# A change to a kernel

A Trainium2 kernel in raw Bass. Each change is traced through the code before it is run; then its result is given, and at the end why.

## The inputs

From the reference program:

~~~python
D_MODEL = 1024
BATCH = 1
SEQ = 256
DEPTH = 2
N_A_LAYERS = DEPTH // 2
N_B_LAYERS = DEPTH - N_A_LAYERS
POOL_WINDOWS = (2, 4, 8, 16)
N_POOL_GROUPS = len(POOL_WINDOWS)
POOL_GROUP = D_MODEL // N_POOL_GROUPS
HEAD_DIM = 64
N_HEADS = D_MODEL // HEAD_DIM
MOBA_BLOCK = 256
MOBA_TOPK = 3
Q_BLOCK = 128
NUM_BUCKETS = 32
MAX_DISTANCE = 128
D_FF = -(-8 * D_MODEL // (3 * 256)) * 256
EPS = 1e-6
DEPTH_2 = 1
CTX_LEN = 256
GRID_W = 64
HG_HEADS = 4
HG_DK = 128
HG_DV = 128
HG_KEY_WIDTH = HG_HEADS * HG_DK
HG_WIDTH = HG_HEADS * HG_DV
HG_CHUNK = 16
CM_CHUNK = 128
CM_GROUPS = 4
CM_WIDTH = 512
CM_GROUP_DIM = CM_WIDTH // CM_GROUPS
ROWS_PER_CHUNK = CM_CHUNK // GRID_W
SPLIT_IDX = (HG_KEY_WIDTH, 2 * HG_KEY_WIDTH, 3 * HG_KEY_WIDTH, 3 * HG_KEY_WIDTH + HG_WIDTH,
             3 * HG_KEY_WIDTH + 2 * HG_WIDTH, 3 * HG_KEY_WIDTH + 2 * HG_WIDTH + 2 * CM_WIDTH)
D_IN = 3 * HG_KEY_WIDTH + 2 * HG_WIDTH + 2 * CM_WIDTH + 2 * D_MODEL
N_EXPERTS = 64
TOP_K = 8
def setup_inputs(seed=0):
    out = dict(first_inputs(seed))
    for name, value in second_inputs(seed + 1).items():
        if name != "x":
            out[name + "_2"] = value
    return out
def setup_inputs(seed=0):
    import zlib
    import numpy as np
    out = dict(_drawn_inputs(seed))
    spreads = {}
    factors = {'ctx_2': 4.952,
     'c_ctx_2': 5.013,
     'g_post_ffn_2': 4.032,
     'lb_logits_2': 6.733,
     'g_hgrn_out_2': 2.775,
     'cm_ln_b_2': 5.651}
    for name, (base, spread) in spreads.items():
        noise = np.random.default_rng([zlib.crc32(name.encode()), seed]).standard_normal(out[name].shape)
        drawn = base * np.exp(spread * noise) if base else spread * noise
        out[name] = jnp.asarray(drawn.astype(out[name].dtype))
    for name, factor in factors.items():
        out[name] = (out[name] * factor).astype(out[name].dtype)
    return out
~~~

## The kernel

This version passes the check below. Parts that the changes do not touch are left out, as marked.

~~~python
import math
from contextlib import ExitStack, contextmanager
import numpy as np
import concourse.bass as bass
from concourse import mybir
P = 128
T = 256
NT = T // P
D = 1024
KD = D // P
D_FF = 2816
HID = 256
FFN_UNITS = D_FF // HID
EXPERTS = 64
MOE_UNITS = EXPERTS + 1
GROUPS = 8
HEADS = 16
# ... lines 18 to 21 left out
GLA_HEADS = 4
CHUNK = 16
CM = 512
# ... lines 25 to 37 left out
NFEAT = _at
# ... lines 39 to 51 left out
NCONST = _at
def constants():
# ... lines 54 to 66 left out
    levels = [inner]
# ... lines 68 to 80 left out
    causal = np.repeat((u <= t).astype(np.int32)[:, None, :], GLA_HEADS, axis=1).reshape(P, GLA_HEADS * P)
# ... lines 82 to 88 left out
class Pos:
# ... lines 90 to 94 left out
    def add(self, name, k=1):
        self.n[name] = self.n.get(name, 0) + k
    @contextmanager
    def loop(self, eng, times, per):
# ... lines 99 to 103 left out
        for name, v in self.n.items():
            d = v - start.get(name, 0)
            assert d == per.get(name, 0), (name, d)
            self.n[name] = v + d * (times - 1)
def program(nc, stream, x, ctx, feat, rows, consts, pool_c, causal_c, buckets_c, rel_bias, w_router, w_spatial, out):
    f32, f32r, i32 = mybir.dt.float32, mybir.dt.float32r, mybir.dt.int32
    ALU, ACT = mybir.AluOpType, mybir.ActivationFunctionType
    AXX = mybir.AxisListType.X
    es = ExitStack()
    with es:
        size = 207 * 1024
        es.enter_context(nc.sbuf_tensor("slab", [P, size // 4], f32))
        slab_at = nc.sbuf_base - size
        def place(start, *wanted):
            made = []
            for name, shape, *dt in wanted:
                n = 4 * int(np.prod(shape[1:]))
                assert start + n <= size, (name, start, n)
# ... lines 122 to 132 stand in the diff
            phase, ("a_hi", [P, NT, HID], f32r), ("a_lo", [P, NT, HID], f32r), ("a_tok", [P, NT, HID]),
            ("sg", [P, NT, HID]))
        pool_m, pool_s, oneh, rb, rv, _ = place(
            unit_end, ("pool_m", [P, 4 * T + 4 * P]), ("pool_s", [P, D]), ("oneh", [BUCKETS, 384]),
            ("rb", [BUCKETS, HEADS]), ("rv", [HEADS, 384]))
        q_even, q_odd, kT, v_tok, pt0, pt1, pr_odd, mx, rs, rr, att_end = place(
            phase, ("q_even", [P, KD, T]), ("q_odd", [P, KD, T]), ("kT", [P, KD, T]), ("v_tok", [P, NT, D]),
            ("pt0", [P, 4, T]), ("pt1", [P, 4, P]), ("pr_odd", [P, 12 * P]), ("mx", [P, 2, 8]), ("rs", [P, 2, 8]),
            ("rr", [P, 8]))
        h2_hi, h2_lo, _ = place(att_end, ("h2_hi", [P, KD, T], f32r), ("h2_lo", [P, KD, T], f32r))
        ada_out, end = place(att_end, ("ada_out", [4, 6 * D]))
        bias, _ = place(size - 4 * HEADS * T, ("bias", [P, HEADS, T]))
        assert end <= size - 4 * HEADS * T
        fin_g, _ = place(unit_end, ("fin_g", [P, D]))
        tail = (size - 4 * (2 * 512 + 2 * D + NT * MOE_UNITS) - 64) // 32 * 32
        s0, gt1, gt2, comb, _ = place(
            tail, ("s0", [P, 2, 512]), ("gt1", [P, D]), ("gt2", [P, D]), ("comb", [P, NT, MOE_UNITS]))
        lb, oml, lbend = place(phase, ("lb", [P, 2, 512]), ("oml", [P, 2, 512]))
        zk, zf, zv, zq, ex, ki_at = place(
            lbend, ("zk", [P, 2, NT, 512]), ("zf", [P, 2, NT, 512]), ("zv", [P, 2, NT, 512]),
            ("zq", [P, 2, NT, 512]), ("ex", [P, 4, GLA_HEADS, P]))
# ... lines 154 to 172 stand in the diff
            ("gsc", [P, NT, 8]), ("gm8", [P, NT, 8]), ("gkeep", [P, NT, 8]), ("gkeep2", [P, NT, 8]),
            ("t64", [P, NT, EXPERTS]), ("wsum", [P, NT]))
        ps = es.enter_context(nc.psum_tensor("ps", [P, 8, 512], f32))
        scratch = nc.dram_tensor("bias_scratch", (HEADS, P, 384), f32, kind="Internal").ap()
        def const(name, rows_=P):
            a, b = CONST[name]
            return cst[0:rows_, a:b]
        def vec(name):
            a, b = FEAT[name]
            return ft[:, a:b]
        ident = const("ident")
# ... lines 184 to 190 left out
        def sem(name):
            assert name not in names
            names.add(name)
            return es.enter_context(nc.semaphore(name))
        loaded = [sem(f"loaded{i}") for i in range(RAW // 2)]
        hi_ready, lo_ready, piece_used = sem("hi_ready"), sem("lo_ready"), sem("piece_used")
        g_free = sem("g_free")
        x_ready, rms_ready, xn_ready = sem("x_ready"), sem("rms_ready"), sem("xn_ready")
        t_done, h_hi, h_lo = sem("t_done"), sem("h_hi"), sem("h_lo")
        silu_ready, act_ready, act_t, act_hi = sem("silu_ready"), sem("act_ready"), sem("act_t"), sem("act_hi")
        dve_step, act_step = sem("dve_step"), sem("act_step")
        in_x, in_first, in_second, in_fin, in_gate, in_ctx, in_merge, in_router = (
            sem("in_x"), sem("in_first"), sem("in_second"), sem("in_fin"), sem("in_gate"), sem("in_ctx"), sem("in_merge"), sem("in_router"))
        bias_mm, bias_rows, bias_out, bias_in = sem("bias_mm"), sem("bias_rows"), sem("bias_out"), sem("bias_in")
        q_zero = sem("q_zero")
        s_done, p_raw, p_exp, p_ready, pt_done, pt0_ready, pt1_ready, pv_done, o_hi, o_lo = (
            sem("s_done"), sem("p_raw"), sem("p_exp"), sem("p_ready"), sem("pt_done"), sem("pt0_ready"),
            sem("pt1_ready"), sem("pv_done"), sem("o_hi"), sem("o_lo"))
        lb_diff, lb_ready, pool_step = sem("lb_diff"), sem("lb_ready"), sem("pool_step")
        c_silu, ad_ready, ada_copied, mod_mm, gate_mm, mod_ready, gate_ready = (
            sem("c_silu"), sem("ad_ready"), sem("ada_copied"), sem("mod_mm"), sem("gate_mm"), sem("mod_ready"),
            sem("gate_ready"))
        gates_done = sem("gates_done")
        sig_ready, f_ready, log_ready, k_ready = (
            sem("sig_ready"), sem("f_ready"), sem("log_ready"), sem("k_ready"))
        flip_mm, flip_ready = sem("flip_mm"), sem("flip_ready")
        cx_r, cx_exp, cx_k, cx_s, cx_ready = sem("cx_r"), sem("cx_exp"), sem("cx_k"), sem("cx_s"), sem("cx_ready")
# ... lines 218 to 224 stand in the diff
        zero_ready, ats_zero = sem("zero_ready"), sem("ats_zero")
        r_w, r_mm, r_sig = sem("r_w"), sem("r_mm"), sem("r_sig")
        res_ready, stored = sem("res_ready"), sem("stored")
        XR_POOL, XR_FFN0, XR_WO, XR_FFN1, XR_FIN, XR_MIX = 2, 4, 6, 8, 10, 12
        LOADS = stream.shape[0]
# ... lines 230 to 233 left out
        def kc(d, t):
            return ex[:, 2 * d + t, :, :].rearrange("p h n -> p (h n)")
        block = es.enter_context(nc.Block())
        @block.sync
        def _(sp):
# ... lines 239 to 243 left out
            sp.dma_start(x_tok[:, :, :], x.rearrange("(t p) d -> p t d", p=P)).then_inc(in_x, 16)
            sp.dma_start(cst[:, :], consts).then_inc(in_first, 16)
            sp.dma_start(ft[:, :], feat).then_inc(in_first, 16)
# ... lines 247 to 258 left out
            sp.dma_start(out.rearrange("(t p) d -> p t d", p=P), x_tok[:, :, :]).then_inc(stored, 16)
            sp.wait_ge(stored, 16)
        @block.gpsimd
        def _(pool):
            def row(dst, name):
                a, b = ROWS[name]
                return pool.dma_start(dst, rows[0:1, a:b].partition_broadcast(P))
            nc.gpsimd.memset(eps[:, :], EPS).then_inc(zero_ready, 1)
            nc.gpsimd.memset(zero[:, :].bitcast(f32), 0.0).then_inc(zero_ready, 1)
            pool.wait_ge(in_first, 48)
            row(pool_s[:, :], "pool_scale").then_inc(in_second, 16)
            pool.dma_start(oneh[:, :], buckets_c).then_inc(in_second, 16)
            pool.dma_start(rb[:, :], rel_bias).then_inc(in_second, 16)
            pool.dma_start(causal[:, :, :].rearrange("p h k -> p (h k)"), causal_c).then_inc(in_second, 16)
# ... lines 273 to 275 left out
            shifted = bass.AP(tensor=scratch.tensor, offset=scratch.offset + P - 1,
                              ap=[[384 - 1, P], [P * 384, HEADS], [1, T]])
            pool.dma_start(bias[:, :, :], shifted).then_inc(bias_in, 16)
            pool.wait_ge(x_ready, XR_FFN0)
            nc.gpsimd.memset(q_even[DH:, :, :], 0.0).then_inc(q_zero, 1)
            nc.gpsimd.memset(q_odd[0:DH, :, :], 0.0).then_inc(q_zero, 1)
            pool.wait_ge(x_ready, XR_WO)
            row(fin_g[:, :], "final_norm").then_inc(in_fin, 16)
            pool.dma_start(ctx_tok[:, :, :], ctx.rearrange("(t p) d -> p t d", p=P)).then_inc(in_ctx, 16)
# ... lines 285 to 290 stand in the diff
            for g, dst in enumerate((gt1, gt2)):
                nc.gpsimd.tensor_tensor(dst[:, :], dst[:, :], gate_rows[:, g, :], ALU.add).then_inc(pool_step, 1)
                pool.wait_ge(pool_step, g + 1)
# ... lines 294 to 303 stand in the diff
        @block.tensor
        def _(pe):
            pos = Pos()
            def three(o, l_hi, l_lo, r_hi, r_lo, start, stop, shared=False):
                pe.matmul(o, l_hi, r_hi, start=start, stop=False, skip_group_check=shared)
# ... lines 309 to 313 left out
            def done(last):
                last.then_inc(piece_used, 1)
# ... lines 316 to 323 left out
            def chunk(hi, lo, kts=tuple(range(KD)), banks=None, waits=True):
                if banks is None:
                    free_fill()
                    b = pos.n.get("fill", 0) % 2
                    banks = (2 * b, 2 * b + 1)
                    pos.add("fill")
                for j in range(len(kts) // 2):
                    slot = piece()
                    for jj in range(2):
                        k = kts[2 * j + jj]
                        if waits:
                            wait_h(k)
                        for t in range(NT):
                            c = slice(jj * 512, (jj + 1) * 512)
                            last = three(ps[:, banks[t], :], hi[tok(k, t)], lo[tok(k, t)], w_hi[:, slot, c],
                                         w_lo[:, slot, c], k == kts[0], k == kts[-1])
                    done(last)
# ... lines 341 to 358 left out
            def norm_t(parts=1):
                for j in range(4):
                    for kk in range(2):
                        for t in range(NT):
                            if j % (4 // parts) == 0 and kk == 0:
                                pe.wait_ge(xn_ready, pos("xn", NT * (j * parts // 4) + t + 1))
# ... lines 365 to 426 left out
            pe.wait_ge(xn_ready, 2)
# ... lines 428 to 505 left out
            def modulation(c):
                if c:
                    pe.wait_ge(ada_copied, c)
                for k in range(KD):
                    if k % 2 == 0:
                        slot = piece()
                    cols = slice((k % 2) * 512, (k % 2 + 1) * 512)
# ... lines 513 to 538 left out
            for c in range(2):
                chunk(x_hi, x_lo, banks=(4 + c, 6 + c), waits=False)
# ... lines 541 to 568 left out
            for _ in range(2):
                chunk(x_hi, x_lo)
            pe.wait_ge(g_free, pos("fill"))
            pe.wait_ge(cx_ready, 2)
            for r, (src, at) in enumerate(((xn, 1), (zv, 1), (zq, 2))):
                if at == 2:
                    pe.wait_ge(silu_g, 1)
                for t in range(NT):
                    s_ = xn[:, t, 0:512] if r == 0 else src[:, 0, t, :]
                    last = pe.matmul(ps[:, 2 * r + 1 - t, :], const("flip"), s_, start=True, stop=True)
                last.then_inc(flip_mm, 1)
            pe.wait_ge(flip_ready, 3)
            for g in range(4):
                d, a = g // 2, g % 2
                if g:
                    pe.wait_ge(sc_end, g)
# ... lines 585 to 591 stand in the diff
                                     start=True, stop=True)
                last.then_inc(sc_e, 1)
                for h in range(GLA_HEADS):
                    c = slice(h * P, (h + 1) * P)
# ... lines 596 to 601 stand in the diff
                pe.wait_ge(sc_m, 9 * (g + 1))
                for h in range(GLA_HEADS):
                    c0 = h * P
                    last = pe.matmul(ps[:, 7, c0:c0 + P], ki[:, h, :], ex[:, 0, h, :], start=True, stop=True,
                                     skip_group_check=True)
                    for lev, half in enumerate((CHUNK, 2 * CHUNK, 4 * CHUNK), 1):
                        for s in range(0, P, 2 * half):
                            last = pe.matmul(ps[s:s + half, 7, c0 + s + half:c0 + s + 2 * half],
                                             ex[:, lev, h, s:s + half], ex[:, lev, h, s + half:s + 2 * half],
                                             start=True, stop=True, skip_group_check=True)
                last.then_inc(sc_at, 1)
                if a == 0:
                    pe.wait_ge(sc_kk, d + 1)
                    for h in range(GLA_HEADS):
                        c = slice(h * P, (h + 1) * P)
                        last = pe.matmul(ps[:, 3, c], kh[:, c], zv[:, d, 0, c], start=True, stop=True)
                    last.then_inc(sc_u, 1)
# ... lines 619 to 643 stand in the diff
                for g in range(GLA_HEADS):
# ... lines 645 to 650 stand in the diff
            for t in range(NT):
                for h in range(GLA_HEADS):
                    last = pe.transpose(ps[:, 4 + h // 2, (h % 2) * T + t * P:(h % 2) * T + (t + 1) * P],
                                        u_tok[:, t, h * P:(h + 1) * P], ident)
            last.then_inc(m_bt, 1)
            chunk(x_hi, x_lo)
            pos.add("h", 8)
            pe.wait_ge(m_blo, 1)
            for c in range(2):
                chunk(g_hi, g_lo, (0, 1, 2, 3), (4 + 2 * c, 5 + 2 * c), waits=False)
                if c == 0:
                    pe.wait_ge(g_free, pos("fill"))
                chunk(g_hi, g_lo, (4, 5, 6, 7), (c, 2 + c), waits=False)
            norm_t(2)
            for k in range(KD):
                wait_h(k)
            for c in range(2):
                chunk(x_hi, x_lo, banks=(4 + c, 6 + c), waits=False)
# ... lines 669 to 681 left out
        def _(act):
            pos = Pos()
            def step(ins):
                ins.then_inc(act_step, 1)
                pos.add("step")
                act.wait_ge(act_step, pos("step"))
            def prep(k):
                for _ in range(k):
# ... lines 690 to 697 left out
                    if pos.i is not None or n >= RING:
                        act.wait_ge(piece_used, pos("piece", 1 - RING))
                    nc.scalar.activation(w_hi[:, n % RING, :], raw[:, n % RAW, :], ACT.Copy).then_inc(hi_ready, 1)
                    pos.add("piece")
            def ahead():
                prep(min(pos.n.get("pe", 0) + RING, N_PIECES) - pos.n.get("piece", 0))
            def root(parts, version=None, div=D):
# ... lines 705 to 708 left out
                nc.scalar.activation(rms[:, :], ss[:, :], ACT.Sqrt, scale=1.0 / div, bias=eps[:, :]).then_inc(
                    rms_ready, 1)
            def norm_hi(targets):
                for n, (dst, gain, shift) in enumerate(targets):
                    for j in range(4):
# ... lines 714 to 717 left out
                        for k in (2 * j, 2 * j + 1):
                            src = ps[:, 4 + j, (k % 2) * T:(k % 2 + 1) * T]
                            if gain is None:
                                ins = nc.scalar.activation(dst[:, k, :], src, ACT.Copy)
                            elif shift is None:
                                ins = nc.scalar.activation(dst[:, k, :], src, ACT.Copy, scale=gain[:, k:k + 1])
                            else:
                                ins = nc.scalar.activation(dst[:, k, :], src, ACT.Identity, scale=gain[:, k:k + 1],
                                                           bias=shift[:, k:k + 1])
                            ins.then_inc(h_hi, 1)
                    pos.add("h", 8)
                pos.add("t_done", 4)
            def unit_silu(b):
                act.wait_ge(piece_used, pos("pe"))
                if pos.i is not None or pos.n.get("act", 0) > 0:
                    act.wait_ge(act_ready, pos("act"))
                for t in range(NT):
                    nc.scalar.activation(sg[:, t, :], ps[:, 2 * b + t, 0:HID], ACT.Silu).then_inc(silu_ready, 1)
# ... lines 736 to 763 left out
            def gates(zf, d, z):
                act.wait_ge(g_free, Z0 + z)
                step(nc.scalar.activation(zk[:, d, :, :], zf[:, d, :, :], ACT.Sigmoid, scale=-1.0))
                nc.scalar.activation(zf[:, d, :, :], zf[:, d, :, :], ACT.Sigmoid).then_inc(sig_ready, 1)
            def log(zf, d, n):
                act.wait_ge(f_ready, n)
                nc.scalar.activation(zf[:, d, :, :], zf[:, d, :, :], ACT.Ln).then_inc(log_ready, 1)
# ... lines 771 to 780 left out
            nc.scalar.activation(csil[:, :, :].rearrange("p k c -> p (k c)"), vec("c"), ACT.Silu).then_inc(c_silu, 1)
# ... lines 782 to 785 left out
            def after_chunks(k):
                for _ in range(k):
                    pos.add("pe", 4)
                    ahead()
# ... lines 790 to 825 left out
            nc.scalar.activation(lb[:, :, :], lbr[:, :, 0, :], ACT.Sigmoid).then_inc(lb_ready, 1)
# ... lines 827 to 836 left out
            for d in range(2):
                act.wait_ge(cx_r, d + 1)
                for t in range(NT):
                    nc.scalar.activation(kc(d, t), ps[:, 4 + 2 * d + t, :], ACT.Exp).then_inc(cx_exp, 1)
            after_chunks(3)
            gates(zf, 0, 7)
            nc.scalar.activation(zq[:, 0, :, :], zq[:, 0, :, :], ACT.Silu).then_inc(silu_g, 1)
            log(zf, 0, 3)
            act.wait_ge(flip_ready, 1)
            step(nc.scalar.activation(zk[:, 1, :, :], zf[:, 1, :, :], ACT.Sigmoid, scale=-1.0))
            nc.scalar.activation(zf[:, 1, :, :], zf[:, 1, :, :], ACT.Sigmoid).then_inc(sig_ready, 1)
            log(zf, 1, 4)
            for g in range(4):
                d, a = g // 2, g % 2
                if g:
# ... lines 852 to 895 stand in the diff
            norm_hi([(x_hi, None, None)])
            for _ in range(2):
                pos.add("pe", 4)
                ahead()
            act.wait_ge(piece_used, pos("pe"))
            root([ps[:, 4 + 2 * t:6 + 2 * t, :].rearrange("p a b -> p (a b)") for t in range(NT)])
            root([x_tok[:, t, :] for t in range(NT)], XR_MIX)
            norm_hi([(x_hi, gains[:, 2, :], mod[:, 24:, 0])])
            act.wait_ge(r_mm, 1)
            nc.scalar.activation(sc[:, :, :], ps[:, 0:2, 0:EXPERTS], ACT.Sigmoid).then_inc(r_sig, 1)
            units(32, 0)
            act.wait_ge(piece_used, pos("pe"))
            root([ps[:, 4 + 2 * t:6 + 2 * t, :].rearrange("p a b -> p (a b)") for t in range(NT)])
        @block.vector
        def _(dve):
            pos = Pos()
            def step(ins):
                ins.then_inc(dve_step, 1)
                pos.add("step")
                dve.wait_ge(dve_step, pos("step"))
            def prep(k):
                for _ in range(k):
                    n = pos.n.get("piece", 0)
                    dve.wait_ge(hi_ready, pos("piece", 1))
                    nc.vector.tensor_tensor(w_lo[:, n % RING, :], raw[:, n % RAW, :],
                                            w_hi[:, n % RING, :].bitcast(f32), ALU.subtract).then_inc(lo_ready, 1)
                    pos.add("piece")
            def ahead():
                prep(min(pos.n.get("pe", 0) + RING, N_PIECES) - pos.n.get("piece", 0))
            def inverse():
                dve.wait_ge(rms_ready, pos("rms", 1))
                pos.add("rms")
                step(nc.vector.reciprocal(rstd[:, :], rms[:, :]))
            def norm_x(src):
                inverse()
                for t in range(NT):
                    nc.vector.tensor_scalar(xn[:, t, :], src[:, t, :], rstd[:, t:t + 1], None,
                                            ALU.mult).then_inc(xn_ready, 1)
            def norm_lo(targets):
                for dst_hi, dst, gain, shift in targets:
                    for k in range(KD):
# ... lines 937 to 939 left out
                        if gain is None:
                            ins = nc.vector.tensor_tensor(dst[:, k, :], src, high, ALU.subtract)
                        elif shift is None:
                            ins = nc.vector.scalar_tensor_tensor(dst[:, k, :], src, gain[:, k:k + 1], high, ALU.mult,
                                                                 ALU.subtract)
                        else:
# ... lines 946 to 950 left out
                            ins = nc.vector.tensor_tensor(dst[:, k, :], tmp, high, ALU.subtract)
                        ins.then_inc(h_lo, 1)
# ... lines 953 to 955 left out
            def add_residual():
                dve.wait_ge(piece_used, pos("pe"))
                for t in range(NT):
                    nc.vector.tensor_tensor(x_tok[:, t, :], x_tok[:, t, :], wide(t), ALU.add).then_inc(x_ready, 1)
            def unit_act(b, weight):
                for t in range(NT):
                    dve.wait_ge(silu_ready, pos("act", t + 1))
                    up = ps[:, 2 * b + t, HID:2 * HID]
                    if weight is None:
                        ins = nc.vector.tensor_tensor(a_tok[:, t, :], sg[:, t, :], up, ALU.mult)
                    else:
                        ins = nc.vector.scalar_tensor_tensor(a_tok[:, t, :], sg[:, t, :], comb[:, t, weight], up,
                                                             ALU.mult, ALU.mult)
                    ins.then_inc(act_ready, 1)
# ... lines 970 to 997 left out
            def copy_queries(c):
                b = pos.n["fill"] % 2
                pos.add("fill")
                dve.wait_ge(piece_used, pos("pe"))
                k = slice(4 * c, 4 * c + 4)
                for r, dst in ((slice(0, DH), q_even), (slice(DH, P), q_odd)):
                    ins = nc.vector.tensor_copy(dst[r, k, :], ps[r, 2 * b:2 * b + 2, :].rearrange(
                        "p a (k t) -> p (a k) t", k=2))
                    if r.start:
                        ins.then_inc(g_free, 1)
                    else:
                        step(ins)
            def copy_fill(dst, transposed=False):
                b = pos.n["fill"] % 2
                pos.add("fill")
                dve.wait_ge(piece_used, pos("pe"))
# ... lines 1014 to 1016 left out
                nc.vector.tensor_copy(dst, src).then_inc(g_free, 1)
# ... lines 1018 to 1025 left out
            dve.wait_ge(piece_used, pos("pe"))
            for t in range(NT):
                step(nc.vector.tensor_tensor(xn[:, t, :], ps[:, 2 * t:2 * t + 2, :].rearrange("p a b -> p (a b)"),
                                             pool_s[:, :], ALU.mult))
                nc.vector.tensor_tensor(x_tok[:, t, :], x_tok[:, t, :], xn[:, t, :], ALU.add).then_inc(x_ready, 1)
# ... lines 1031 to 1054 left out
            def raw_scores(b):
# ... lines 1056 to 1060 left out
                for n, (pr, src, rel) in enumerate((
# ... lines 1062 to 1065 left out
                    nc.vector.reduce_max(mx[:, b % 2, 4 * n:4 * n + 4], pr, AXX, negate=True).then_inc(p_raw, 1)
            def copy_modulation(c):
                pos.add("pe", 4)
                ahead()
                dve.wait_ge(piece_used, pos("pe"))
                nc.vector.tensor_copy(ada_out[:, c * 512:(c + 1) * 512], ps[0:4, 7, :]).then_inc(ada_copied, 1)
            raw_scores(0)
            for b in range(4):
# ... lines 1074 to 1078 left out
                nc.vector.tensor_tensor(p1, p1, rr[:, 4:8].unsqueeze(2).to_broadcast([P, 4, T]),
                                        ALU.mult).then_inc(p_ready, 1)
# ... lines 1081 to 1089 left out
                nc.vector.tensor_tensor(x_lo[:, 2 * b:2 * b + 2, :],
                                        ps[:, 6, :].rearrange("p (k t) -> p k t", k=2),
                                        x_hi[:, 2 * b:2 * b + 2, :].bitcast(f32), ALU.subtract).then_inc(o_lo, 1)
# ... lines 1093 to 1101 left out
            for n, (g, m, c) in enumerate((("g_pre_mix", 8, 0), ("g_pre_mix", 8, 1), ("g_pre_ffn", 32, 0))):
                ins = nc.vector.scalar_tensor_tensor(gains[:, n, :], mod[:, m:m + 8, c], 1.0, vec(g), ALU.add, ALU.mult)
                if n < 2:
                    step(ins)
                else:
                    ins.then_inc(mod_ready, 1)
# ... lines 1108 to 1124 left out
            for t in range(NT):
                nc.vector.scalar_tensor_tensor(x_tok[:, t, :], x_tok[:, t, :], rstd[:, t:t + 1], fin_g[:, :],
                                               ALU.mult, ALU.mult).then_inc(x_ready, 1)
            def take(dst):
                pos.add("pe", 4)
                ahead()
                b = pos.n["fill"] % 2
                pos.add("fill")
                dve.wait_ge(piece_used, pos("pe"))
                nc.vector.tensor_copy(dst, ps[:, 2 * b:2 * b + 2, :]).then_inc(g_free, 1)
# ... lines 1135 to 1159 left out
            for d in range(2):
                for t in range(NT):
                    dve.wait_ge(cx_exp, 2 * d + t + 1)
                    nc.vector.tensor_tensor(kc(d, t), kc(d, t), zk[:, d, t, :], ALU.mult).then_inc(cx_k, 1)
# ... lines 1164 to 1170 left out
            for r, dst in enumerate((zf, zv, zq)):
                dve.wait_ge(flip_mm, r + 1)
                nc.vector.tensor_copy(dst[:, 1, :, :], ps[:, 2 * r:2 * r + 2, :]).then_inc(flip_ready, 1)
            forget(zf, 1, 4)
            dve.wait_ge(ats_zero, 1)
            for g in range(4):
                d, a = g // 2, g % 2
                dve.wait_ge(sc_t, g + 1)
                dve.wait_ge(sc_x, 9 * (g + 1))
                if a == 0:
                    step(nc.vector.tensor_copy(dt[:, :, :], qp[:, :, P - 1:P]))
                qt = ps[:, 0, :].rearrange("p (h t) -> p h t", h=4)
                kt = ps[:, 1, :].rearrange("p (h t) -> p h t", h=4)
                for dst, src in ((ex[:, 0, :, :], qt), (ki[:, :, :], kt), (qp[:, :, :], qt)):
                    nc.vector.tensor_tensor(dst, dst, src, ALU.mult).then_inc(sc_m, 1)
                for lev, half in enumerate((CHUNK, 2 * CHUNK, 4 * CHUNK), 1):
                    for side, src in ((1, qt), (0, kt)):
# ... lines 1188 to 1193 stand in the diff
                if a == 0:
                    dve.wait_ge(sc_kh, d + 1)
                    nc.vector.tensor_tensor(kh[:, :], kh[:, :], zk[:, d, 0, :], ALU.mult).then_inc(sc_kk, 1)
                    dve.wait_ge(sc_u, d + 1)
                    for h in range(GLA_HEADS):
                        c = slice(h * P, (h + 1) * P)
# ... lines 1200 to 1209 stand in the diff
            sq8 = sq[:, :, :].rearrange("p t (h n) -> p (t h) n", h=GLA_HEADS)
# ... lines 1211 to 1250 stand in the diff
                    c = slice(g * P, (g + 1) * P)
                    ins = nc.vector.scalar_tensor_tensor(u_tok[:, t, c], ps[:, 6 + t, c], ft[:, bs + g:bs + g + 1],
                                                         u_tok[:, t, c], ALU.add, ALU.mult)
                    if t == 1 and g == 3:
# ... lines 1255 to 1265 stand in the diff
                    ahead()
# ... lines 1267 to 1276 stand in the diff
                ahead()
            def gated_residual(gate, ready):
                inverse()
                for t in range(NT):
                    step(nc.vector.scalar_tensor_tensor(xn[:, t, :], wide(t), rstd[:, t:t + 1], gate[:, :], ALU.mult,
                                                        ALU.mult))
                    nc.vector.tensor_tensor(x_tok[:, t, :], x_tok[:, t, :], xn[:, t, :], ALU.add).then_inc(ready, 1)
            gated_residual(gt1, x_ready)
            norm_x(x_tok)
# ... lines 1286 to 1289 left out
            norm_lo([(x_hi, x_lo, gains[:, 2, :], mod[:, 24:, 0])])
# ... lines 1291 to 1321 left out
def kernel(**inputs):
    import concourse.bacc as _bacc
    from concourse.bass_utils import run_bass_kernel_spmd as _run
    nc, arrays, _ = assemble(_bacc, inputs)
    r = _run(nc, [arrays], core_ids=[0])
    return r.results[0]["out_dram"].reshape(1, T, D)
def stream_of(a):
    pieces = []
    def cols(w, c0, width=512):
# ... lines 1331 to 1350 left out
    for c in range(4):
        cols(a["w_kv"], c * 512)
    for c in range(2):
        cols(a["w_q"][0], c * 512)
    for c in range(ADA_CHUNKS):
        cols(a["w_ada_2"][0], c * 512)
    for c in range(2):
        cols(a["w_o"][0], c * 512)
    ffn(1)
# ... lines 1360 to 1366 stand in the diff
        cols(a["w_branch_b_2"][0], c * 512)
    for c in range(2):
        cols(a["w_out_2"][0], c * 512)
    egu, edn = a["w_expert_gu_2"][0], a["w_expert_down_2"][0]
    units([(egu[e], 0, HID) for e in range(EXPERTS)] + [(a["w_shared_gu_2"][0], 0, HID)],
          [(edn[e], 0) for e in range(EXPERTS)] + [(a["w_shared_down_2"][0], 0)])
# ... lines 1373 to 1376 left out
def layouts(a):
    consts, pool, causal, buckets = constants()
    feat = np.zeros((P, NFEAT), np.float32)
# ... lines 1380 to 1418 left out
~~~

## The check

Each version is built for the chip and then run in the instruction-level simulator with its race detector on. The run must end, and the outputs must be finite and agree with the reference within bounds. A version can fail by a data race, a semaphore race, a deadlock, NaN or inf, wrong values, a read of memory that it has not written, or a refusal by the build. The simulator fills memory that was never written with NaN and refuses most reads of bytes that still belong to an earlier tile.

## Change 1, to the kernel above

~~~diff
--- before.py
+++ after.py
@@ -122,11 +122,11 @@
                 made.append(nc.alloc_sbuf_tensor_at(name, shape, dt[0] if dt else f32, offset=slab_at + start))
                 start += (n + 31) // 32 * 32
             return (*made, start)
-        (raw, w_hi, w_lo, x_tok, x_hi, x_lo, xn, cst, causal, ft, eps, zero, ss, rms, rstd, mod, gains, csil, ad,
-         phase) = place(
+        raw, w_hi, w_lo, x_tok, x_hi, x_lo, xn_at = place(
             0, ("raw", [P, RAW, PIECE]), ("w_hi", [P, RING, PIECE], f32r), ("w_lo", [P, RING, PIECE], f32r),
-            ("x_tok", [P, NT, D]), ("x_hi", [P, KD, T], f32r), ("x_lo", [P, KD, T], f32r), ("xn", [P, NT, D]),
-            ("cst", [P, NCONST]), ("causal", [P, GLA_HEADS, P], i32), ("ft", [P, NFEAT]), ("eps", [P, 1]),
+            ("x_tok", [P, NT, D]), ("x_hi", [P, KD, T], f32r), ("x_lo", [P, KD, T], f32r))
+        (xn, cst, causal, ft, eps, zero, ss, rms, rstd, mod, gains, csil, ad, phase) = place(
+            xn_at, ("xn", [P, NT, D]), ("cst", [P, NCONST]), ("causal", [P, GLA_HEADS, P], i32), ("ft", [P, NFEAT]), ("eps", [P, 1]),
             ("zero", [P, P], f32r), ("ss", [P, 2]), ("rms", [P, 2]), ("rstd", [P, 2]), ("mod", [P, 48, 2]),
             ("gains", [P, 3, KD]), ("csil", [P, KD, 2]), ("ad", [P, KD, 4], f32r))
         a_hi, a_lo, a_tok, sg, unit_end = place(
@@ -154,19 +154,22 @@
         ki, qp, ats, kh, s1, dt, o_dir_at = place(
             ki_at, ("ki", [P, GLA_HEADS, P]), ("qp", [P, GLA_HEADS, P]), ("ats", [P, GLA_HEADS, P]),
             ("kh", [P, 512]), ("s1", [P, GLA_HEADS, P]), ("dt", [P, GLA_HEADS, 1]))
-        o_dir, end = place(o_dir_at, ("o_dir", [P, 2, NT, 512]))
-        assert end <= tail
+        o_dir, o_dir_end = place(o_dir_at, ("o_dir", [P, 2, NT, 512]))
         zf_c, _ = place(o_dir_at, ("zf_c", [P, 2, NT, 512]))
         zv_c, _ = place(ki_at, ("zv_c", [P, NT, 512]))
         lbr, gate_rows, ctx_tok, end = place(
             unit_end + 4 * D, ("lbr", [P, 2, 2, 512]), ("gate_rows", [P, 4, D]), ("ctx_tok", [P, NT, D]))
         assert end <= tail
-        sgl, u_tok, vl, ga, gb, g_hi, g_lo, ln_g, ln_b, wst, sq, st8, st8b, mean, end = place(
-            phase, ("sgl", [P, NT, 512]), ("u_tok", [P, NT, CM]), ("vl", [P, NT, CM]), ("ga", [P, NT, D]),
-            ("gb", [P, NT, D]), ("g_hi", [P, KD, T], f32r), ("g_lo", [P, KD, T], f32r), ("ln_g", [P, CM]),
-            ("ln_b", [P, CM]), ("wst", [P, GLA_HEADS, P]), ("sq", [P, NT, CM]), ("st8", [P, 8]), ("st8b", [P, 8]),
+        sgl, u_tok, end = place(phase, ("sgl", [P, NT, 512]), ("u_tok", [P, NT, CM]))
+        assert end <= lbend
+        vl, ga0, _ = place(xn_at, ("vl", [P, NT, CM]), ("ga0", [P, NT, 512]))
+        sq, ga1, gb0, gb1, g_hi, g_lo, st8, st8b, mean, end = place(
+            lbend, ("sq", [P, NT, CM]), ("ga1", [P, NT, 512]), ("gb0", [P, NT, 512]), ("gb1", [P, NT, 512]),
+            ("g_hi", [P, KD, T], f32r), ("g_lo", [P, KD, T], f32r), ("st8", [P, 8]), ("st8b", [P, 8]),
             ("mean", [P, 2]))
-        assert end <= lbend + 4 * (8 * 1024 + 9 * 512)
+        assert end <= o_dir_at
+        ln_g, ln_b, wst, end = place(o_dir_end, ("ln_g", [P, CM]), ("ln_b", [P, CM]), ("wst", [P, GLA_HEADS, P]))
+        assert end <= tail
         (wr, wr_hi, wr_lo, br, sc, sel, best, gsc, gm8, gkeep, gkeep2, t64, wsum, _) = place(
             unit_end, ("wr", [P, KD, EXPERTS]), ("wr_hi", [P, KD, EXPERTS], f32r), ("wr_lo", [P, KD, EXPERTS], f32r),
             ("br", [P, EXPERTS]), ("sc", [P, NT, EXPERTS]), ("sel", [P, NT, EXPERTS]), ("best", [P, NT, 8, 8]),
@@ -218,7 +221,7 @@
         (sc_e, sc_t, sc_x, sc_m, sc_at, sc_ats, sc_r, sc_kh, sc_kk, sc_u, sc_o, sc_end, sc_flip, sc_sum) = (
             sem(n) for n in ("sc_e", "sc_t", "sc_x", "sc_m", "sc_at", "sc_ats", "sc_r", "sc_kh", "sc_kk", "sc_u",
                              "sc_o", "sc_end", "sc_flip", "sc_sum"))
-        silu_g, gelu_r, gate_r = sem("silu_g"), sem("gelu_r"), sem("gate_r")
+        silu_g, gelu_r, gate_r, side_free = sem("silu_g"), sem("gelu_r"), sem("gate_r"), sem("side_free")
         (m_ms, m_rms, m_a, m_at, m_ahi, m_alo, m_v, m_z, m_b, m_bt, m_bhi, m_blo) = (
             sem(n) for n in ("m_ms", "m_rms", "m_a", "m_at", "m_ahi", "m_alo", "m_v", "m_z", "m_b", "m_bt", "m_bhi",
                              "m_blo"))
@@ -285,6 +288,9 @@
             for k, name in enumerate(("gt1_b", "gt2_b", "g_post_mix", "g_post_ffn")):
                 row(gate_rows[:, k, :], name).then_inc(in_gate, 16)
             row(lbr[:, :, :, :].rearrange("p a b c -> p (a b c)"), "lb").then_inc(in_gate, 16)
+            row(ln_g[:, :], "ln_g").then_inc(in_merge, 16)
+            row(ln_b[:, :], "ln_b").then_inc(in_merge, 16)
+            pool.dma_start(wst[:, :, :].rearrange("p g q -> p (g q)"), w_spatial).then_inc(in_merge, 16)
             pool.wait_ge(in_gate, 80)
             nc.gpsimd.tensor_tensor(lbr[:, :, 0, :], lbr[:, :, 0, :], lbr[:, :, 1, :], ALU.subtract).then_inc(lb_diff, 1)
             pool.wait_ge(gate_ready, 1)
@@ -294,10 +300,6 @@
                 nc.gpsimd.tensor_tensor(dst[:, :], dst[:, :], gate_rows[:, 2 + g, :], ALU.mult).then_inc(gates_done, 1)
             pool.wait_ge(cx_ready, 2)
             nc.gpsimd.memset(ats[:, :, :], 0.0).then_inc(ats_zero, 1)
-            pool.wait_ge(sc_sum, 2)
-            row(ln_g[:, :], "ln_g").then_inc(in_merge, 16)
-            row(ln_b[:, :], "ln_b").then_inc(in_merge, 16)
-            pool.dma_start(wst[:, :, :].rearrange("p g q -> p (g q)"), w_spatial).then_inc(in_merge, 16)
             pool.wait_ge(x_ready, XR_MIX)
             pool.dma_start(wr[:, :, :].rearrange("p k e -> p (k e)"), w_router).then_inc(in_router, 16)
             row(br[:, :], "b_router").then_inc(in_router, 16)
@@ -585,7 +587,9 @@
                 pe.wait_ge(log_ready, 3 + d)
                 pe.wait_ge(k_ready, 3 + d)
                 for h in range(GLA_HEADS):
-                    pe.matmul(ps[:, 2 + h, :], zf[:, d, a, h * P:(h + 1) * P], const("levels"), start=True,
+                    if h >= 2:
+                        pe.wait_ge(sc_x, 9 * g + 2 * (h - 1))
+                    pe.matmul(ps[:, 2 + h % 2, :], zf[:, d, a, h * P:(h + 1) * P], const("levels"), start=True,
                               stop=True).then_inc(sc_e, 1)
                 for h in range(GLA_HEADS):
                     last = pe.matmul(ps[:, 6, h * P:(h + 1) * P], zf[:, d, a, h * P:(h + 1) * P], const("prefix"),
@@ -596,6 +600,9 @@
                     pe.transpose(ps[:, 0, c], zq[:, d, a, c], ident)
                     last = pe.transpose(ps[:, 1, c], zk[:, d, a, c], ident)
                 last.then_inc(sc_t, 1)
+                if g:
+                    pe.wait_ge(side_free, g)
+                chunk(x_hi, x_lo, banks=(4, 5))
                 if a == 0:
                     pe.wait_ge(sc_x, 9 * (g + 1))
                     pe.matmul(ps[:, 2, :], const("after"), zf[:, d, 0, :], start=True, stop=True).then_inc(sc_r, 1)
@@ -619,25 +626,16 @@
                 pe.wait_ge(sc_ats, g + 1)
                 for h in range(GLA_HEADS):
                     c = slice(h * P, (h + 1) * P)
-                    pe.matmul(ps[:, 4, c], ats[:, h, :], zv[:, d, a, c], start=True, stop=False)
+                    pe.matmul(ps[:, 0, c], ats[:, h, :], zv[:, d, a, c], start=True, stop=False)
                     state = s0[:, d, c] if a == 0 else s1[:, h, :]
-                    last = pe.matmul(ps[:, 4, c], qp[:, h, :], state, start=False, stop=True)
+                    last = pe.matmul(ps[:, 0, c], qp[:, h, :], state, start=False, stop=True)
                 last.then_inc(sc_o, 1)
             pe.wait_ge(sc_end, 4)
             for t in range(NT):
-                last = pe.matmul(ps[:, 5 + 1 - t, :], const("flip"), o_dir[:, 1, t, :], start=True, stop=True)
+                last = pe.matmul(ps[:, 2 + 1 - t, :], const("flip"), o_dir[:, 1, t, :], start=True, stop=True)
             last.then_inc(sc_flip, 1)
             pe.wait_ge(sc_sum, 2)
-            for _ in range(3):
-                chunk(x_hi, x_lo)
-            pe.wait_ge(m_a, 1)
-            for t in range(NT):
-                for h in range(GLA_HEADS):
-                    last = pe.transpose(ps[:, 4 + h // 2, (h % 2) * T + t * P:(h % 2) * T + (t + 1) * P],
-                                        o_dir[:, 0, t, h * P:(h + 1) * P], ident)
-            last.then_inc(m_at, 1)
-            for _ in range(2):
-                chunk(x_hi, x_lo)
+            chunk(x_hi, x_lo)
             pe.wait_ge(in_merge, 48)
             pe.wait_ge(m_v, 1)
             for t in range(NT):
@@ -645,6 +643,13 @@
                     c = slice(g * P, (g + 1) * P)
                     last = pe.matmul(ps[:, 6 + t, c], wst[:, g, :], vl[:, t, c], start=True, stop=True)
             last.then_inc(m_z, 1)
+            pe.wait_ge(m_a, 1)
+            pe.wait_ge(side_free, 4)
+            for t in range(NT):
+                for h in range(GLA_HEADS):
+                    last = pe.transpose(ps[:, 4 + h // 2, (h % 2) * T + t * P:(h % 2) * T + (t + 1) * P],
+                                        o_dir[:, 0, t, h * P:(h + 1) * P], ident)
+            last.then_inc(m_at, 1)
             chunk(x_hi, x_lo)
             pe.wait_ge(m_b, 1)
             pe.wait_ge(m_alo, 1)
@@ -852,44 +857,42 @@
                     act.wait_ge(sc_end, g)
                 for h in range(GLA_HEADS):
                     act.wait_ge(sc_e, 5 * g + h + 1)
-                    nc.scalar.activation(ex[:, :, h, :], ps[:, 2 + h, :].rearrange("p (l t) -> p l t", l=4),
+                    nc.scalar.activation(ex[:, :, h, :], ps[:, 2 + h % 2, :].rearrange("p (l t) -> p l t", l=4),
                                          ACT.Exp).then_inc(sc_x, 1)
-                    nc.scalar.activation(ki[:, h, :], ps[:, 2 + h, 0:P], ACT.Exp, scale=-1.0).then_inc(sc_x, 1)
+                    nc.scalar.activation(ki[:, h, :], ps[:, 2 + h % 2, 0:P], ACT.Exp, scale=-1.0).then_inc(sc_x, 1)
                 act.wait_ge(sc_e, 5 * g + 5)
                 nc.scalar.activation(qp[:, :, :], ps[:, 6, :].rearrange("p (h t) -> p h t", h=4),
                                      ACT.Exp).then_inc(sc_x, 1)
                 if a == 0:
                     act.wait_ge(sc_r, d + 1)
                     nc.scalar.activation(kh[:, :], ps[:, 2, :], ACT.Exp).then_inc(sc_kh, 1)
-            act.wait_ge(sc_sum, 2)
-            def function(c, dst, fn, ready):
+                after_chunks(1)
+                dst, fn, ready = ((vl, ACT.Gelu_apprx_tanh, gelu_r), (u_tok, ACT.Gelu_apprx_tanh, gelu_r),
+                                  (sgl, ACT.Silu, silu_g), (ga0, ACT.Sigmoid, gate_r))[g]
+                act.wait_ge(side_free, g + 1)
+                nc.scalar.activation(dst[:, :, :], dst[:, :, :], fn).then_inc(ready, 1)
+                if g == 2:
+                    act.wait_ge(m_ms, 1)
+                    nc.scalar.activation(rms[:, :], ss[:, :], ACT.Sqrt, scale=1.0 / CM, bias=eps[:, :]
+                                         ).then_inc(m_rms, 1)
+            def function(c, dst):
                 act.wait_ge(g_free, Z0 + 8 + c)
-                nc.scalar.activation(dst, dst, fn).then_inc(ready, 1)
-            act.wait_ge(m_ms, 1)
+                nc.scalar.activation(dst[:, :, :], dst[:, :, :], ACT.Sigmoid).then_inc(gate_r, 1)
+            act.wait_ge(m_ms, 2)
             nc.scalar.activation(st8b[:, :], st8[:, :], ACT.Sqrt, scale=1.0 / P, bias=eps[:, :]).then_inc(m_rms, 1)
             after_chunks(1)
-            function(0, sgl[:, :, :], ACT.Silu, silu_g)
-            after_chunks(1)
-            function(1, u_tok[:, :, :], ACT.Gelu_apprx_tanh, gelu_r)
-            after_chunks(1)
-            function(2, vl[:, :, :], ACT.Gelu_apprx_tanh, gelu_r)
+            function(0, ga1)
             act.wait_ge(m_at, 1)
             ga_, _ = FEAT["g_hgrn"]
             nc.scalar.activation(g_hi[:, 0:4, :], ps[:, 4:6, :].rearrange("p a (h t) -> p (a h) t", h=2), ACT.Copy,
                                  scale=ft[:, ga_:ga_ + 1]).then_inc(m_ahi, 1)
             after_chunks(1)
-            act.wait_ge(m_ms, 2)
-            nc.scalar.activation(rms[:, :], ss[:, :], ACT.Sqrt, scale=1.0 / CM, bias=eps[:, :]).then_inc(m_rms, 1)
-            function(3, ga[:, :, 0:512], ACT.Sigmoid, gate_r)
-            after_chunks(1)
-            function(4, ga[:, :, 512:], ACT.Sigmoid, gate_r)
-            after_chunks(1)
-            function(5, gb[:, :, 0:512], ACT.Sigmoid, gate_r)
+            function(1, gb0)
             act.wait_ge(m_bt, 1)
             nc.scalar.activation(g_hi[:, 4:8, :], ps[:, 4:6, :].rearrange("p a (h t) -> p (a h) t", h=2),
                                  ACT.Copy).then_inc(m_bhi, 1)
             after_chunks(1)
-            function(6, gb[:, :, 512:], ACT.Sigmoid, gate_r)
+            function(2, gb1)
             for _ in range(4):
                 pos.add("pe", 2)
                 ahead()
@@ -1188,6 +1191,10 @@
                         dst = ex[:, lev, :, :].rearrange("p h (b s u) -> p h b s u", s=2, u=half)[:, :, :, side, :]
                         part = src.rearrange("p h (b s u) -> p h b s u", s=2, u=half)[:, :, :, side, :]
                         nc.vector.tensor_tensor(dst, dst, part, ALU.mult).then_inc(sc_m, 1)
+                pos.add("pe", 4)
+                ahead()
+                dve.wait_ge(piece_used, pos("pe"))
+                nc.vector.tensor_copy((vl, u_tok, sgl, ga0)[g][:, :, :], ps[:, 4:6, :]).then_inc(side_free, 1)
                 dve.wait_ge(sc_at, g + 1)
                 nc.vector.copy_predicated(ats[:, :, :], causal[:, :, :],
                                           ps[:, 7, :].rearrange("p (h t) -> p h t", h=4)).then_inc(sc_ats, 1)
@@ -1200,10 +1207,30 @@
                         step(nc.vector.scalar_tensor_tensor(s1[:, h, :], s0[:, d, c], dt[:, h, :], ps[:, 3, c],
                                                             ALU.mult, ALU.add))
                 dve.wait_ge(sc_o, g + 1)
-                nc.vector.tensor_copy(o_dir[:, d, a, :], ps[:, 4, :]).then_inc(sc_end, 1)
+                nc.vector.tensor_copy(o_dir[:, d, a, :], ps[:, 0, :]).then_inc(sc_end, 1)
+                if g == 1:
+                    dve.wait_ge(gelu_r, 1)
+                    step(nc.vector.reduce_sum(mean[:, :], vl[:, :, :], AXX))
+                    step(nc.vector.tensor_scalar(mean[:, :], mean[:, :], -1.0 / CM, None, ALU.mult))
+                    for t in range(NT):
+                        step(nc.vector.tensor_scalar(vl[:, t, :], vl[:, t, :], mean[:, t:t + 1], None, ALU.add))
+                    step(nc.vector.tensor_tensor(sq[:, :, :], vl[:, :, :], vl[:, :, :], ALU.mult))
+                    nc.vector.reduce_sum(ss[:, :], sq[:, :, :], AXX).then_inc(m_ms, 1)
+                if g == 2:
+                    dve.wait_ge(in_merge, 48)
+                    dve.wait_ge(m_rms, 1)
+                    step(nc.vector.reciprocal(rstd[:, :], rms[:, :]))
+                    for t in range(NT):
+                        step(nc.vector.scalar_tensor_tensor(vl[:, t, :], vl[:, t, :], rstd[:, t:t + 1], ln_g[:, :],
+                                                            ALU.mult, ALU.mult))
+                        ins = nc.vector.tensor_tensor(vl[:, t, :], vl[:, t, :], ln_b[:, :], ALU.add)
+                        if t == 0:
+                            step(ins)
+                        else:
+                            ins.then_inc(m_v, 1)
             dve.wait_ge(sc_flip, 1)
             for t in range(NT):
-                nc.vector.tensor_tensor(o_dir[:, 0, t, :], o_dir[:, 0, t, :], ps[:, 5 + t, :],
+                nc.vector.tensor_tensor(o_dir[:, 0, t, :], o_dir[:, 0, t, :], ps[:, 2 + t, :],
                                         ALU.add).then_inc(sc_sum, 1)
             o = o_dir[:, 0, :, :]
             o8 = o.rearrange("p t (h n) -> p (t h) n", h=GLA_HEADS)
@@ -1211,40 +1238,19 @@
             dve.wait_ge(sc_sum, 2)
             step(nc.vector.tensor_tensor(sq[:, :, :], o, o, ALU.mult))
             nc.vector.reduce_sum(st8[:, :], sq8, AXX).then_inc(m_ms, 1)
-            dve.wait_ge(m_rms, 1)
+            dve.wait_ge(m_rms, 2)
             step(nc.vector.reciprocal(st8b[:, :], st8b[:, :]))
             step(nc.vector.tensor_tensor(o8, o8, st8b[:, :].unsqueeze(2).to_broadcast([P, 8, P]), ALU.mult))
-            take(sgl[:, :, :])
             dve.wait_ge(silu_g, 2)
             nc.vector.tensor_tensor(o, o, sgl[:, :, :], ALU.mult).then_inc(m_a, 1)
-            take(u_tok[:, :, :])
-            take(vl[:, :, :])
+            take(ga1[:, :, :])
             gh, _ = FEAT["g_hgrn"]
             dve.wait_ge(m_ahi, 1)
             nc.vector.scalar_tensor_tensor(g_lo[:, 0:4, :], ps[:, 4:6, :].rearrange("p a (h t) -> p (a h) t", h=2),
                                            ft[:, gh:gh + 1], g_hi[:, 0:4, :].bitcast(f32), ALU.mult,
                                            ALU.subtract).then_inc(m_alo, 1)
+            dve.wait_ge(m_z, 1)
             dve.wait_ge(gelu_r, 2)
-            dve.wait_ge(in_merge, 48)
-            step(nc.vector.reduce_sum(mean[:, :], vl[:, :, :], AXX))
-            step(nc.vector.tensor_scalar(mean[:, :], mean[:, :], -1.0 / CM, None, ALU.mult))
-            for t in range(NT):
-                step(nc.vector.tensor_scalar(vl[:, t, :], vl[:, t, :], mean[:, t:t + 1], None, ALU.add))
-            step(nc.vector.tensor_tensor(sq[:, :, :], vl[:, :, :], vl[:, :, :], ALU.mult))
-            nc.vector.reduce_sum(ss[:, :], sq[:, :, :], AXX).then_inc(m_ms, 1)
-            take(ga[:, :, 0:512])
-            dve.wait_ge(m_rms, 2)
-            step(nc.vector.reciprocal(rstd[:, :], rms[:, :]))
-            for t in range(NT):
-                step(nc.vector.scalar_tensor_tensor(vl[:, t, :], vl[:, t, :], rstd[:, t:t + 1], ln_g[:, :], ALU.mult,
-                                                    ALU.mult))
-                ins = nc.vector.tensor_tensor(vl[:, t, :], vl[:, t, :], ln_b[:, :], ALU.add)
-                if t == 0:
-                    step(ins)
-                else:
-                    ins.then_inc(m_v, 1)
-            take(ga[:, :, 512:])
-            dve.wait_ge(m_z, 1)
             bs, _ = FEAT["b_spatial"]
             for t in range(NT):
                 for g in range(GLA_HEADS):
@@ -1255,11 +1261,11 @@
                         ins.then_inc(m_b, 1)
                     else:
                         step(ins)
-            take(gb[:, :, 0:512])
+            take(gb0[:, :, :])
             dve.wait_ge(m_bhi, 1)
             nc.vector.tensor_tensor(g_lo[:, 4:8, :], ps[:, 4:6, :].rearrange("p a (h t) -> p (a h) t", h=2),
                                     g_hi[:, 4:8, :].bitcast(f32), ALU.subtract).then_inc(m_blo, 1)
-            take(gb[:, :, 512:])
+            take(gb1[:, :, :])
             for c in range(2):
                 for _ in range(2):
                     pos.add("pe", 2)
@@ -1267,10 +1273,11 @@
                 dve.wait_ge(gate_r, 3 + c)
                 dve.wait_ge(piece_used, pos("pe"))
                 cols = slice(c * 512, (c + 1) * 512)
+                ga, gb = ((ga0, gb0), (ga1, gb1))[c]
                 for t in range(NT):
                     for bank, gate in ((4 + 2 * c + t, ga), (c + 2 * t, gb)):
-                        step(nc.vector.tensor_tensor(gate[:, t, cols], gate[:, t, cols], ps[:, bank, :], ALU.mult))
-                    nc.vector.tensor_tensor(xn[:, t, cols], ga[:, t, cols], gb[:, t, cols], ALU.add).then_inc(xn_ready, 1)
+                        step(nc.vector.tensor_tensor(gate[:, t, :], gate[:, t, :], ps[:, bank, :], ALU.mult))
+                    nc.vector.tensor_tensor(xn[:, t, cols], ga[:, t, :], gb[:, t, :], ALU.add).then_inc(xn_ready, 1)
             norm_lo([(x_hi, x_lo, None, None)])
             for _ in range(2):
                 pos.add("pe", 4)
@@ -1360,7 +1367,7 @@
     w_in = a["w_in_2"][0]
     for c in (1, 2, 3):
         cols(w_in, c * 512)
-    for c in (1, 2, 3, 0, 4, 5, 6, 7, 8, 9, 10):
+    for c in (1, 2, 3, 0, 6, 5, 4, 7, 8, 9, 10):
         cols(w_in, c * 512)
     for c in range(2):
         cols(a["w_branch_a_2"][0], c * 512)
~~~

### Trace

1. The hunks, in the diff's order.
- Layout: `place` is split so that `xn_at` is known. `vl` and `ga0` go over `xn`. `sgl` and `u_tok` go over `lb` and `oml`. `sq`, `ga1`, `gb0`, `gb1`, `g_hi`, `g_lo`, `st8`, `st8b`, `mean` start at `lbend`. `ln_g`, `ln_b`, `wst` follow `o_dir`.
- Semaphores: new `side_free`.
- GpSimd: the three `in_merge` DMAs move before `pool.wait_ge(in_gate, 80)`.
- PE: the level matmuls use banks 2 and 3 in turn. A side chunk in banks 4 and 5 runs per trip. Scan output moves to bank 0, and the flip to banks 2 and 3. The A transposes move after the spatial matmuls.
- ACT: side functions and the layer-norm root run inside the scan loop.
- DVE: a side copy per trip, layer-norm work at g=1 and g=2, new gate names in the merge.
- Stream: column order becomes 1, 2, 3, 0, 6, 5, 4, 7 and onward.

2. Stream against consumers. The side copies go to `(vl, u_tok, sgl, ga0)[g]`. After the four chunks 1, 2, 3, 0, the old order was 4 to `sgl`, 5 to `u_tok`, 6 to `vl`, 7 to `ga[0:512]`. The new order 6, 5, 4, 7 gives `vl`, `u_tok`, `sgl`, `ga0`, then 8, 9, 10 for `ga1`, `gb0`, `gb1`. The columns agree.

3. Level banks. For h=2 in trip g, PE waits `sc_x` at 9g+2, which is both ACT reads of h=0, before bank 2 is rewritten. For h=3 it waits 9g+4, both reads of h=1. At g=0 these are 2 and 4. At g=3 they are 29 and 31. ACT increments in order, two per head and one for `qp`, so nine per trip. The reuse is ordered.

4. Side chunk banks. Could banks 4 and 5 be rewritten before DVE has copied them? PE waits `side_free` at g for g=1, 2, 3, and at 4 before the A transposes. DVE increments after each copy, which first waits `piece_used`. At g=0 `pe.wait_ge(cx_ready, 2)` and `flip_ready` at 3 stand in front. Bank 0 takes the scan output only after `sc_m` at 9(g+1), hence after DVE's reads of `qt`, and the next trip waits `sc_end`. These orders hold.

5. Progress. At g=0 PE issues the chunk before the `after` matmul, and ACT waits `sc_r` before `after_chunks(1)`. Does the chunk need pieces that ACT has not prepared? `ahead()` keeps RING pieces beyond `pe`, and a chunk takes four. The value of RING is left out, though ordinary chunks rest on the same lead. DVE reaches its `piece_used` wait after `sc_m`, which needs only `sc_t` and `sc_x`. No cycle shows.

6. `xn` as a home for `vl` and `ga0`. The flip matmuls read `xn[:, t, 0:512]`, and DVE waits `flip_mm` before the loop. `vl` takes bytes 0 to 4095, `ga0` 4096 to 8191. In the merge at c=0, t=1 the write `xn[:, 1, 0:512]` falls on `ga0[:, 0, :]`, whose last use was t=0 on the same queue with waited steps between. `ga0[:, 1, :]` is overwritten only at c=1, t=1, and c=1 uses `ga1` and `gb1`. PE finished reading `vl` by `m_z`. This closes.

7. `sgl` and `u_tok`: `lb` and `oml` are 4096 bytes each, so the end equals `lbend`. Their copies come at g=2 and g=1, after `forget(zf, 1, 4)` on DVE.

8. Offsets from `lbend`. Old names: `zk` 0 to 8191, `zf` to 16383, `zv` to 24575, `zq` to 32767, `ex` 32768 to 40959. New names: `sq` 0 to 4095, `ga1` to 8191, `gb0` to 12287, `gb1` to 16383, `g_hi` to 24575, `g_lo` to 32767, `st8` at 32768, `st8b` at 32800, `mean` at 32832. `sq` is `zk[:, 0]`. At the end of g=1, PE's transposes and the `kh` product of direction 0 are behind `sc_t` and `sc_o`, so that early use is free. `mean` is the word pair `ex[:, 0, 0, 16:18]`.

9. When is `mean` used? At g=1 DVE issues `tensor_copy(o_dir...).then_inc(sc_end, 1)`, giving `sc_end` = 2, and only then `reduce_sum(mean[:, :], ...)`, the scaling, and two `tensor_scalar` adds reading `mean[:, t:t + 1]`. Each is stepped on `dve_step`, which no other engine is printed as waiting on.

10. Who touches `ex` then? ACT at g=2 does `act.wait_ge(sc_end, 2)`, then `act.wait_ge(sc_e, 11)`, then `activation(ex[:, :, h, :], ...)` with h=0, which writes `ex[:, 0, 0, 0:128]`, the `mean` words included. Does `sc_e` = 11 imply the mean work is over? PE at g=2 waits `sc_end` at 2, `log_ready` at 4 and `k_ready` at 4, then issues the h=0 matmul. The last two belong to the earlier preparation of direction 1. Nothing waits for `m_ms`: ACT waits `m_ms` at 1 only after its g=2 exponentials and side function. ACT's earlier wait, `side_free` at 2, was met before `sc_end` reached 2.

11. So ACT's exponential and DVE's write and reads of `mean` are both released by the same `sc_end` increment, with no edge between them. If ACT lands first, DVE destroys two decay factors. If ACT lands between, the mean becomes an exponential. Separate engines order only through semaphores, as the Trainium skill's architecture overview states.

12. Remaining places. `st8` and `st8b` are touched after the scan, when `ex` is dead. `ln_g` starts about 66 KiB past `phase`, over the tail of `ada_out` on partitions 0 to 3. Its DMA follows `XR_WO`, while the modulation matmuls precede the `w_o` chunk in PE's order; some of those lines are left out. `m_ms` and `m_rms` go 1 then 2 in one order.

13. Weighing. Banks, counts and stream order hold. The overlap of `mean` with `ex` while the scan still runs is present on every schedule, and no wait separates the accesses. The values would suffer too, but the race detector should report the unordered SBUF accesses first. The forecast is a data race at the transition from g=1 to g=2.

Verdict before the run: it fails with a data race (chance of passing: 4 in 100).

### Result

The version failed with a data race.

~~~text
RaceCondition: Single-core race (core 0)
WRITE(ex_102) without proper synchronization with prior op WRITE(mean_127) which is DVE instruction #565, but this WRITE is only synchronized with DVE instructions through #563.
Prior Instruction I-6261 : DVE TensorScalarPtr wait:S[dve_step]>=75 out=[dt.float32@mean_127_set:[[2, 128], [1, 2]]] in=[dt.float32@mean_127_set:[[2, 128], [1, 2]], -0.001953125] op0=AluOpType.mult reverse0=False op1=AluOpType.bypass reverse1=False apply_transpose=False is_tensor_scalar_addr=False is_scalar_tensor_tensor=False is_tensor_tensor_scan=False negate_second_output=False  update:S[dve_step]++1
Current Instruction I-5002 : ACT Activation wait:S[sc_e]>=11 out=[dt.float32@ex_102_set:[[2048, 128], [512, 4], [1, 128]]] in=[dt.float32@ps_set+1024:[[4096, 128], [1, 512]], 0, 1, 0] func=ActivationFunctionType.Exp  update:S[sc_x]++1
~~~

## Trying a fix

Steps 8 to 11 found this fault: I-5002, released by `sc_e` 11, is the `ex` exponential; I-6261 is the scaling of `mean`, DVE #565, beyond the covered #563. `mean` needs bytes idle during the scan: the start of `ga0`, which DVE alone touches until g=3.

~~~diff
--- before.py
+++ after.py
@@ -164,8 +164,8 @@
         assert end <= lbend
         vl, ga0, _ = place(xn_at, ("vl", [P, NT, CM]), ("ga0", [P, NT, 512]))
-        sq, ga1, gb0, gb1, g_hi, g_lo, st8, st8b, mean, end = place(
+        mean, _ = place(xn_at + 4 * NT * CM, ("mean", [P, 2]))
+        sq, ga1, gb0, gb1, g_hi, g_lo, st8, st8b, end = place(
             lbend, ("sq", [P, NT, CM]), ("ga1", [P, NT, 512]), ("gb0", [P, NT, 512]), ("gb1", [P, NT, 512]),
-            ("g_hi", [P, KD, T], f32r), ("g_lo", [P, KD, T], f32r), ("st8", [P, 8]), ("st8b", [P, 8]),
-            ("mean", [P, 2]))
+            ("g_hi", [P, KD, T], f32r), ("g_lo", [P, KD, T], f32r), ("st8", [P, 8]), ("st8b", [P, 8]))
         assert end <= o_dir_at
         ln_g, ln_b, wst, end = place(o_dir_end, ("ln_g", [P, CM]), ("ln_b", [P, CM]), ("wst", [P, GLA_HEADS, P]))
~~~

`mean` now starts 4096 bytes into `xn`. DVE has waited `flip_mm` before writing there, and every use of `mean` ends at g=1, before its own copy fills `ga0` at g=3. No space is added, and no count changes. The new alias needs nothing more. The remaining risk is a fault that the first race hid, such as the early `ln_g` DMA over `ada_out`, or a left-out line; the printed counts and banks otherwise agree. Chance of passing: 84 in 100.

The patched version passed the check.

The run confirms that with `mean` over the start of `ga0` the check finds no race, and no second fault shows; the patched version was not run on a chip. The patch cures the fault: `mean` no longer shares bytes with `ex`. It adds no wait and gives up no overlap. The printed code shows no other buffer in the same position. The forecast's `ada_out` worry concerned left-out lines, and no run tested that DMA move alone.

## Why change 1 failed

Engines synchronize only through semaphores, as the code's waits and the Trainium skill's architecture overview have it, so bytes that two engines use, at least one of them writing, need semaphore waits that order the uses. Before the change the `mean` work ran after the scan, behind `sc_sum` at 2, when no exponential was left to write the bytes of `mean`, which then lay in `kh`, not in `ex`. A chip would be harmed on an unlucky timing (not run): a wrong mean, or two spoiled decay factors.

The trace in hindsight. The forecast was right, by the true cause. Step 8 decided it by placing `mean` at byte 32832, inside `ex`, and steps 9 to 11 by finding no wait on `m_ms` before the Exp. The offsets, 9g+2 and 9g+4, `sc_e` = 11 and about 66 KiB (67616 bytes) recount correctly. One statement is inexact: step 11 says the `sc_end` increment releases both sides, but DVE does not wait on `sc_end`; its `mean` work follows the `o_dir` copy in program order, behind `gelu_r` at 1. The missing edge is the same. Step 5 rests on a left-out RING and step 12 partly on left-out modulation lines; the failure alone settles neither, though the patched version keeps those lines and passed the simulator.

To carry over. When work is moved from after a loop into it, check every buffer the moved work touches against the bytes the loop still reads or writes, and for each overlap between engines in which at least one side writes, find the waits that order the two uses.
